# A change to a kernel

A Trainium2 kernel in raw Bass. Each change is traced through the code before it is run; then its result is given, and at the end why.

## The inputs

From the reference program:

~~~python
D_MODEL = 1024
BATCH = 1
SEQ = 2048
DEPTH = 2
CHUNK = 64
HEAD_DIM = 64
RMS_EPS = 1e-6
ATTN_SCALE = HEAD_DIM ** -0.5
A_HEADS = 4
A_V_DIM = 2 * HEAD_DIM
A_QK = A_HEADS * 2 * HEAD_DIM
A_WIDTH = A_HEADS * A_V_DIM
A_Q_BLOCK = 128
B_HEADS = 8
B_KV_HEADS = 2
B_GROUP = B_HEADS // B_KV_HEADS
B_WIDTH = B_HEADS * HEAD_DIM
B_KV = B_KV_HEADS * HEAD_DIM
WINDOW = 128
WINDOW_CHUNKS = WINDOW // CHUNK
T5_BUCKETS = 32
T5_MAX_DIST = 128
C_HEADS = 16
C_WIDTH = C_HEADS * HEAD_DIM
C_LEFT_CHUNKS = 8
C_BAND = (C_LEFT_CHUNKS + 1) * CHUNK
C_REL_CLIP = 128
EVEN_SIZES = (A_QK, A_QK, A_WIDTH, A_WIDTH, B_WIDTH, B_KV, B_KV, B_WIDTH)
EVEN_IN = 2 * A_QK + 2 * A_WIDTH + 2 * B_WIDTH + 2 * B_KV
EVEN_OUT = A_WIDTH + B_WIDTH
ODD_IN = 4 * C_WIDTH
N_EVEN = (DEPTH + 1) // 2
N_ODD = DEPTH // 2
kernel_name = 'chunk_causal_hybrid_diffattn_swa_chunkattn'
_drawn_inputs = setup_inputs
def setup_inputs(seed: int = 0) -> dict:
    key = jax.random.key(seed)
    ks = jax.random.split(key, 12)
    def nrm(k, shape, scale):
        return jax.random.normal(k, shape, jnp.float32) * scale
    return {
        'x': nrm(ks[0], (BATCH, SEQ, D_MODEL), 1.0),
        'norm_g': 1.0 + nrm(ks[1], (DEPTH, D_MODEL), 0.02),
        'final_g': 1.0 + nrm(ks[2], (D_MODEL,), 0.02),
        't5_table': nrm(ks[3], (T5_BUCKETS, A_HEADS + B_HEADS), 0.2),
        'w_in_even': nrm(ks[4], (N_EVEN, D_MODEL, EVEN_IN), D_MODEL ** -0.5),
        'w_out_even': nrm(ks[5], (N_EVEN, EVEN_OUT, D_MODEL), EVEN_OUT ** -0.5),
        'lam_params': nrm(ks[6], (N_EVEN, 4, HEAD_DIM), 0.1),
        'subln_g': 1.0 + nrm(ks[7], (N_EVEN, A_V_DIM), 0.02),
        'sinks': nrm(ks[8], (N_EVEN, B_HEADS), 0.5),
        'w_in_odd': nrm(ks[9], (N_ODD, D_MODEL, ODD_IN), D_MODEL ** -0.5),
        'w_out_odd': nrm(ks[10], (N_ODD, C_WIDTH, D_MODEL), C_WIDTH ** -0.5),
        'c_rel_bias': nrm(ks[11], (N_ODD, C_HEADS, 2 * C_REL_CLIP + 1), 0.2),
    }
def setup_inputs(seed=0):
    import zlib
    import numpy as np
    out = dict(_drawn_inputs(seed))
    spreads = {}
    factors = {'norm_g': 4.019, 'final_g': 7.758, 'subln_g': 8.0, 'sinks': 64.0, 'c_rel_bias': 7.612}
    for name, (base, spread) in spreads.items():
        noise = np.random.default_rng([zlib.crc32(name.encode()), seed]).standard_normal(out[name].shape)
        drawn = base * np.exp(spread * noise) if base else spread * noise
        out[name] = jnp.asarray(drawn.astype(out[name].dtype))
    for name, factor in factors.items():
        out[name] = (out[name] * factor).astype(out[name].dtype)
    return out
~~~

## The kernel

This version passes the check below. Parts that the changes do not touch are left out, as marked.

~~~python
from contextlib import ExitStack
import concourse.bass as bass
from concourse import mybir
F32 = mybir.dt.float32
F32R = mybir.dt.float32r
ALU = mybir.AluOpType
ACT = mybir.ActivationFunctionType
AX = mybir.AxisListType
P = 128
SEQ, D = 2048, 1024
KC = D // P
TILES = SEQ // P
BLK = 512
NBLK = SEQ // BLK
TPB = BLK // P
HD = 64
EPS = 1e-6
SCALE = HD ** -0.5
A_HEADS, B_HEADS, B_GROUP, C_HEADS = 4, 8, 4, 16
# ... lines 20 to 27 stand in the diff
WMAX = 320
def t5_runs():
    half = BUCKETS // 2
# ... lines 31 to 37 left out
    for i in range(REL):
        b = bucket(i - 255)
        if runs and runs[-1][2] == b:
            runs[-1][1] += 1
        else:
            runs.append([i, 1, b])
# ... lines 44 to 49 stand in the diff
        self.semaphores = []
    def clear_before(self, eng):
        for sem in self.before.semaphores if self.before else []:
            eng.sem_clear(sem)
    def sb(self, name, shape, dt=F32):
        return self.ctx.enter_context(self.nc.sbuf_tensor(f"{self.name}_{name}", shape, dt))
    def ps(self, name, shape):
        return self.ctx.enter_context(self.nc.psum_tensor(f"{self.name}_{name}", shape, F32))
    def sem(self, name):
        self.semaphores.append(self.ctx.enter_context(self.nc.semaphore(f"{self.name}_{name}")))
        return self.semaphores[-1]
    def sems(self, name, n):
        return [self.sem(f"{name}{i}") for i in range(n)]
def prepare(nc, before, keep, src, scr):
    with ExitStack() as ctx:
        st = Stage(nc, ctx, "prep", before)
# ... lines 66 to 69 left out
        tab_a = st.sb("tab_a", [A_HEADS, BUCKETS])
        tab_b = st.sb("tab_b", [B_HEADS, BUCKETS])
        tab_c = st.sb("tab_c", [C_HEADS, 2 * CLIP + 1])
        row_a = st.sb("row_a", [A_HEADS, REL])
        row_b = st.sb("row_b", [B_HEADS, REL])
        row_c = st.sb("row_c", [C_HEADS, REL])
        sub_g = st.sb("sub_g", [P, 1])
        loaded, stored = st.sem("loaded"), st.sem("stored")
        ident_set, rows_set, chain, dots_set, exps_set = (st.sem(x) for x in ("ident_set", "rows_set", "chain", "dots_set", "exps_set"))
# ... lines 79 to 109 left out
        def _(dve):
            links = [0]
            def link(ins):
                links[0] += 1
                ins.then_inc(chain, 1)
                dve.wait_ge(chain, links[0])
            dve.wait_ge(loaded, 96)
            link(nc.vector.tensor_tensor(prod[:, :, :], lam_sb[:, 0:4:2, :], lam_sb[:, 1:4:2, :], ALU.mult))
            nc.vector.reduce_sum(dots[:, :], prod[:, :, :], AX.X).then_inc(dots_set, 1)
            for row, tab, heads in ((row_a, tab_a, A_HEADS), (row_b, tab_b, B_HEADS)):
                for start, length, b in t5_runs():
                    last = nc.vector.tensor_copy(row[:, start:start + length], tab[:, b:b + 1].to_broadcast([heads, length]))
                link(last)
# ... lines 123 to 132 stand in the diff
            link(nc.vector.tensor_scalar(keep["nlam"][:, :], keep["nlam"][:, :], -LAM_INIT, None, ALU.add))
        return st
def project(nc, before, name, keep, x_dram, g_dram, w_dram, qk, gates, v_cols, qh, ql, gt, v_dram):
    with ExitStack() as ctx:
        st = Stage(nc, ctx, name, before)
# ... lines 138 to 142 left out
        hi_out = st.sb("hi_out", [P, 2, BLK], F32R)
        lo_out = st.sb("lo_out", [P, 2, BLK], F32R)
# ... lines 145 to 148 left out
        ssq, mean, root, inv = (st.sb(x, [P, TILES]) for x in ("ssq", "mean", "root", "inv"))
        turned = [st.ps(f"turned{i}", [P, KC, P]) for i in range(2)]
# ... lines 151 to 155 left out
        sq_done, mean_done, root_done, inv_done, xn_done, turned_done, h_hi_done, h_lo_done = (
            st.sem(x) for x in ("sq_done", "mean_done", "root_done", "inv_done", "xn_done", "turned_done", "h_hi_done", "h_lo_done"))
        w_loaded, w_hi_done, w_lo_done = (st.sem(x) for x in ("w_loaded", "w_hi_done", "w_lo_done"))
        mm_done, act_done, dve_done = (st.sem(x) for x in ("mm_done", "act_done", "dve_done"))
        stored_a, stored_b = st.sems("stored_a", 2), st.sems("stored_b", 2)
        held_pool = st.sem("held_pool")
# ... lines 162 to 169 stand in the diff
        for turns, slabs in v_cols:
            groups.append((turns, [("v", parts, out) for parts, out in slabs]))
        def units_of(slab):
            kind, parts, _ = slab
            return TILES if kind == "v" else NBLK * (sum(p[2] for p in parts) // P)
# ... lines 175 to 197 left out
        def act_unit(act, slab, v, du_, k, turn):
            kind, parts, _ = slab
            buf = v % 2
            act.wait_ge(mm_done, v + 1 + du_ * turn)
            if v >= 2:
# ... lines 203 to 210 stand in the diff
                n = sum(p[2] for p in parts) // 2
                nc.scalar.activation(f_out[:, buf, 0:n], ps[:, 0:n], ACT.Copy).then_inc(act_done, 1)
        def dve_unit(dve, slab, v, du_, k, turn):
            kind, parts, _ = slab
            buf = v % 2
            dve.wait_ge(act_done, v + 1 + du_ * turn)
            if v >= 2:
# ... lines 218 to 225 stand in the diff
                n = sum(p[2] for p in parts) // 2
                nc.vector.tensor_copy(f_out[:, buf, n:2 * n], ps[:, n:2 * n]).then_inc(dve_done, 1)
        @block.gpsimd
        def _(pool):
            st.clear_before(pool)
            def body(slab, s, ds_, u, du_, turn, before):
# ... lines 232 to 234 left out
                at = 0
# ... lines 236 to 247 left out
                nc.gpsimd.tensor_tensor(w_lo[:, s % 2, 0:KC * n], w_raw[:, 0:KC * n], w_hi[:, s % 2, 0:KC * n].bitcast(F32),
                                        ALU.subtract).then_inc(w_lo_done, 1)
            each_slab(pool, body)
        @block.sync
        def _(sp):
            if norm:
                sp.dma_start(g_sb[:, :], g_dram.partition_broadcast(P)).then_inc(g_loaded, 16)
# ... lines 255 to 261 stand in the diff
                    sp.wait_ge(act_done, v + 1 + du_ * turn)
                    sp.dma_start(qh[rows, b * BLK:(b + 1) * BLK], hi_out[:, buf, :].bitcast(F32)).then_inc(stored_a[buf], 16)
                    sp.wait_ge(dve_done, v + 1 + du_ * turn)
                    sp.dma_start(ql[rows, b * BLK:(b + 1) * BLK], lo_out[:, buf, :].bitcast(F32)).then_inc(stored_b[buf], 16)
                elif kind == "gate":
# ... lines 267 to 269 left out
                    for part, sem in enumerate((stored_a[buf], stored_b[buf])):
                        at = part * BLK // 2
# ... lines 272 to 321 left out
                        act_unit(act, slab, u + k, du_, k, turn)
            each_slab(act, body)
        @block.vector
# ... lines 325 to 330 stand in the diff
            if norm:
                dve.wait_ge(g_loaded, 16)
                mean_square(0)
# ... lines 334 to 341 stand in the diff
                        mean_square(t + 1)
                if t == 0:
                    dve.wait_ge(w_hi_done, 1)
                    nc.vector.tensor_tensor(w_lo[:, 0, 0:n], w_raw[:, 0:n], w_hi[:, 0, 0:n].bitcast(F32), ALU.subtract).then_inc(w_lo_done, 1)
# ... lines 346 to 358 left out
        def _(pe):
# ... lines 360 to 369 left out
            def body(slab, s, ds_, u, du_, turn, before):
# ... lines 371 to 373 left out
                for k in range(units_of(slab)):
# ... lines 375 to 384 left out
                    for c in range(KC):
                        for wt, ht in ((w_hi, h_hi), (w_hi, h_lo), (w_lo, h_hi)):
# ... lines 387 to 390 left out
                            else:
                                b, cc = divmod(k, n // P)
                                last = nc.tensor.matmul(acc[v % 4][:, :], wt[:, half, c * n + cc * P:c * n + (cc + 1) * P],
# ... lines 394 to 397 left out
def toeplitz(row_dram, head):
    one = row_dram[head:head + 1, 0:1]
    return bass.AP(tensor=one.tensor, offset=one.offset, ap=[[1, P], [1, NEAR]])
def diff_attn(nc, before, keep, scr):
    with ExitStack() as ctx:
        st = Stage(nc, ctx, "a", before)
# ... lines 404 to 418 stand in the diff
        inv_sum = st.sb("inv_sum", [P, 4, 2])
        ratio = st.sb("ratio", [P, 1])
        RING = 5
        logits = [st.ps(f"logits{i}", [P, BLK]) for i in range(RING)]
        turned = [st.ps(f"turned{i}", [P, BLK]) for i in range(2)]
        o_ps = st.ps("o", [P, P])
        head_loaded = [st.sems(f"head_loaded{b}_", NBLK) for b in range(2)]
        bias_loaded, flipped, bias_made, mask_set, chain = (st.sem(x) for x in ("bias_loaded", "flipped", "bias_made", "mask_set", "chain"))
        qk_done, max_done, exp_done, diff_done, turned_done, prob_t_done, pv_done, out_done, sq_done = (
            st.sem(x) for x in ("qk_done", "max_done", "exp_done", "diff_done", "turned_done", "prob_t_done", "pv_done", "out_done", "sq_done"))
# ... lines 429 to 432 left out
        parts = {}
# ... lines 434 to 443 left out
        turns = {}
# ... lines 445 to 453 left out
        def _(sp):
            for h in range(A_HEADS):
                sp.dma_start(bias_raw[:, h, :], toeplitz(scr["row_a"], h)).then_inc(bias_loaded, 16)
            for h in range(A_HEADS):
# ... lines 458 to 460 left out
                for n in range(NBLK):
                    cols = slice(n * BLK, (n + 1) * BLK)
                    loaded = head_loaded[b][n]
                    for m in range(2):
                        q_at = (2 * h + m) * HD
                        k_at = A_W + q_at
                        for part_, at, other in ((scr["qh"], 0, HD), (scr["ql"], HD, 0)):
                            sp.dma_start(k_sb[b][m][at:at + HD, cols].bitcast(F32), part_[k_at:k_at + HD, cols]).then_inc(loaded, 16)
                            sp.dma_start(q_sb[b][m][0][at:at + HD, cols].bitcast(F32), part_[q_at:q_at + HD, cols]).then_inc(loaded, 16)
                            sp.dma_start(q_sb[b][m][1][other:other + HD, cols].bitcast(F32), part_[q_at:q_at + HD, cols]).then_inc(loaded, 16)
                    sp.dma_start(v_sb[:, b, n * TPB:(n + 1) * TPB, :],
                                 scr["v0"][cols, h * P:(h + 1) * P].rearrange("(t p) c -> p t c", p=P)).then_inc(loaded, 16)
            for h in range(A_HEADS):
                sp.wait_ge(norm_out, NBLK * (h + 1))
                sp.dma_start(scr["ot"][h * P:(h + 1) * P, :], prob[h // 2][h % 2][:, :]).then_inc(stored, 16)
            sp.wait_ge(stored, 16 * A_HEADS)
# ... lines 477 to 484 stand in the diff
                h, i = steps[g]
                if m == 0 and i % TPB == 0:
                    pe.wait_ge(head_loaded[h % 2][i // TPB], 16 * LOADS * (h // 2 + 1))
                for n, at, tiles in parts[g, m]:
                    if n >= RING:
                        pe.wait_ge(exp_done, n - RING + 1)
                    for s in range(2):
                        q = q_sb[h % 2][m][s][:, i * P:(i + 1) * P]
                        last = nc.tensor.matmul(logits[n % RING][:, 0:tiles * P], q, k_sb[h % 2][m][:, at * P:(at + tiles) * P],
# ... lines 494 to 524 left out
            for n in range(A_HEADS * NBLK):
# ... lines 526 to 528 left out
                for t in range(TPB):
                    last = nc.tensor.transpose(turned[n % 2][:, t * P:(t + 1) * P], out[:, n * TPB + t, :], keep["ident"][:, :])
                last.then_inc(norm_turned, 1)
        @block.vector
        def _(dve):
            links = [0]
            def link(ins):
                links[0] += 1
                ins.then_inc(chain, 1)
# ... lines 538 to 563 stand in the diff
                k = len(parts[g, 0])
                dve.wait_ge(exp_done, parts[g, 1][-1][0] + 1)
                link(nc.vector.reduce_sum(row_sum[:, :], part_sum[:, g % 2, :, 0:k], AX.X))
                link(nc.vector.reciprocal(inv_sum[:, g % 4, :], row_sum[:, :]))
                link(nc.vector.scalar_tensor_tensor(out=ratio[:, :], in0=row_sum[:, 0:1], scalar=keep["nlam"][:, 0:1],
                                                    in1=inv_sum[:, g % 4, 1:2], op0=ALU.mult, op1=ALU.mult))
                nc.vector.scalar_tensor_tensor(out=prob[g % 2][0][:, 0:n], in0=prob[g % 2][1][:, 0:n], scalar=ratio[:, 0:1],
                                               in1=prob[g % 2][0][:, 0:n], op0=ALU.mult, op1=ALU.add).then_inc(diff_done, 1)
            def output(g):
                dve.wait_ge(pv_done, g + 1)
# ... lines 574 to 581 stand in the diff
                if 1 <= g <= G:
                    difference(g - 1)
# ... lines 584 to 586 left out
                    output(g - 2)
            dve.wait_ge(sq_done, G)
# ... lines 589 to 594 stand in the diff
        def _(act):
            def exponentials(g, m):
                j = (2 * g + m) % 4
                act.wait_ge(max_done, 2 * g + m + 1)
                if g >= 2:
                    if m == 0:
                        act.wait_ge(turned_done, turns[g - 2][-1][0] + 1)
                    else:
# ... lines 603 to 609 stand in the diff
                for n, at, tiles in turns[g]:
                    act.wait_ge(turned_done, n + 1)
                    nc.scalar.activation(prob_t[:, g % 2, at * P:(at + tiles) * P], turned[n % 2][:, 0:tiles * P], ACT.Copy).then_inc(prob_t_done, 1)
# ... lines 613 to 628 left out
            for n in range(A_HEADS * NBLK):
                h, b = divmod(n, NBLK)
                act.wait_ge(norm_turned, n + 1)
                nc.scalar.activation(prob[h // 2][h % 2][:, b * BLK:(b + 1) * BLK], turned[n % 2][:, :], ACT.Copy,
                                     scale=keep["sub_g"][:, 0:1]).then_inc(norm_out, 1)
        return st
def band_attn(nc, before, name, keep, scr, heads, back, q_row, k_row, group, v_dram, bias_row, o_row, sinks, w_dram, w_hi, w_lo):
    with ExitStack() as ctx:
        st = Stage(nc, ctx, name, before)
# ... lines 638 to 653 stand in the diff
        o_ps = [st.ps(f"o{i}", [HD, BLK]) for i in range(2)]
        HALVES = 2
        HALF = SEQ // HALVES
# ... lines 657 to 664 stand in the diff
        w_raw = st.sb("w_raw", [P, KC, W_PART])
        w_loaded, w_hi_done, w_lo_done = (st.sem(x) for x in ("w_loaded", "w_hi_done", "w_lo_done"))
# ... lines 667 to 673 stand in the diff
        def each_step(eng, step, depth):
            for k in range(PERIOD):
                step(k, 0)
            with eng.Fori(1, heads // 2) as turn:
# ... lines 678 to 681 left out
        def width(k):
            return min(k % TILES, back) + 1
        block = ctx.enter_context(nc.Block())
        @block.sync
        def _(sp):
# ... lines 687 to 721 left out
            for b in range(2):
                sp.wait_ge(stored[b], 16 * heads * NBLK // 2)
        @block.gpsimd
        def _(pool):
            st.clear_before(pool)
            masks = [0]
            def mask(ins):
# ... lines 729 to 736 stand in the diff
                mask(nc.gpsimd.memset(bias_all[0:HD, :, 0:HD], MASKED))
# ... lines 738 to 752 stand in the diff
                    pool.wait_ge(w_lo_done, turn)
                pool.dma_start(w_raw[:, :, :], w_v[:, :, cols]).then_inc(w_loaded, 16)
# ... lines 755 to 768 left out
        def _(pe):
            def step(k, turn):
                first = isinstance(turn, int)
                base = PERIOD * turn
                if k < G:
                    b, i, w = k // TILES % 2, k % TILES, width(k)
# ... lines 775 to 781 stand in the diff
                    cuts.append((END - near * P, END, i - near + 1))
                    for lo, hi, tile in cuts:
                        for s in range(2):
                            last = nc.tensor.matmul(s_ps[:, lo:hi], q_sb[b][s][:, i * P:(i + 1) * P],
                                                    k_sb[b][:, tile * P:tile * P + hi - lo], start=s == 0, stop=s == 1)
                    last.then_inc(qk_done, 1)
# ... lines 788 to 796 left out
                if k >= LAG_V or not first:
# ... lines 798 to 803 left out
                    for t in range(w):
                        tile = j % TILES - w + 1 + t
                        last = nc.tensor.matmul(o_ps[n % 2][:, j % TPB * P:(j % TPB + 1) * P], v_sb[:, j // TILES % 2, tile, :],
                                                prob_t[:, j % 2, t * P:(t + 1) * P], start=t == 0, stop=t == w - 1)
                    last.then_inc(pv_done, 1)
            pe.wait_ge(bias_loaded, 16 * heads)
            for n in range(heads // 2):
                if n >= 2:
                    pe.wait_ge(bias_made, n - 1)
# ... lines 813 to 818 stand in the diff
            for n in range(heads // 2):
# ... lines 820 to 825 stand in the diff
                first = isinstance(turn, int)
                base = PERIOD * turn
                def link(ins):
                    count["n"] += 1
                    ins.then_inc(chain, 1)
                    dve.wait_ge(chain, count["n"] + LINKS * (turn - 1 if not first else 0))
                if k < G:
                    b, i, w, j = k // TILES % 2, k % TILES, width(k), k % 4
                    s_ps = logits[k % 2]
# ... lines 835 to 869 stand in the diff
                for k in range(PERIOD):
                    step(k, turn)
            count["n"] += LINKS * (heads // 2 - 2)
            step(G, 0)
        @block.scalar
        def _(act):
            def step(k, turn):
                first = isinstance(turn, int)
                base = PERIOD * turn
                if k >= LAG_T or not first:
                    j = k - LAG_T
                    if j < G:
                        act.wait_ge(turned_done, j + 1 + base)
                        if j >= 2 or not first:
                            act.wait_ge(pv_done, j - 1 + base)
                        n = width(j) * P
                        nc.scalar.activation(prob_t[:, j % 2, 0:n], turned[:, 0:n], ACT.Copy).then_inc(prob_t_done, 1)
                if k < G:
                    w, j = width(k), k % 4
# ... lines 889 to 899 stand in the diff
                    act.wait_ge(pv_done, j + 1 + base)
                    if n >= 2 or not first:
                        act.wait_ge(stored[n % 2], 16 * (n // 2) + 8 * BLOCKS * turn)
                    nc.scalar.activation(o_out[:, n % 2, :], o_ps[n % 2][:, :], ACT.Copy).then_inc(o_done, 1)
            each_step(act, step, LAG_V)
        return st
def output(nc, before, name, keep, scr, x_dram, w_hi, w_lo, y_dram, norm_dram, gain_dram):
    with ExitStack() as ctx:
        st = Stage(nc, ctx, name, before)
# ... lines 909 to 916 left out
        ssq, mean, root, inv = (st.sb(x, [P, TILES]) for x in ("ssq", "mean", "root", "inv"))
# ... lines 918 to 922 left out
        sq_done, mean_done, root_done, inv_done, normed = (st.sem(x) for x in ("sq_done", "mean_done", "root_done", "inv_done", "normed"))
# ... lines 924 to 960 left out
        def _(act):
# ... lines 962 to 968 left out
            for t in range(TILES):
# ... lines 970 to 974 left out
                nc.scalar.activation(junk[:, :], y_sb[:, t % 2, :], ACT.Square, accum_out=ssq[:, t:t + 1]).then_inc(sq_done, 1)
                act.wait_ge(mean_done, t + 1)
# ... lines 977 to 982 stand in the diff
                    dve.wait_ge(blk_loaded[b % 2], 32 * (b // 2 + 1))
                tokens = slice(t % TPB * P, (t % TPB + 1) * P)
                m = o_sb[:, t // TPB % 2, :, tokens]
                nc.vector.tensor_tensor(m, m, g_sb[:, t // TPB % 2, :, tokens], ALU.mult).then_inc(mixed, 1)
                dve.wait_ge(hi_done, t + 1)
                nc.vector.tensor_tensor(m_lo[:, t % 2, :, :], m, m_hi[:, t % 2, :, :].bitcast(F32), ALU.subtract).then_inc(lo_done, 1)
            split(0)
            dve.wait_ge(gain_loaded, 16)
            for t in range(TILES):
# ... lines 992 to 998 left out
                for half in range(2):
                    u = 2 * t + half
                    dve.wait_ge(mm_done, u + 1)
                    cols = slice(half * BLK, (half + 1) * BLK)
                    nc.vector.tensor_tensor(y_sb[:, t % 2, cols], acc[u % 4][:, :], x_sb[:, t % 2, cols], ALU.add).then_inc(y_done, 1)
# ... lines 1004 to 1011 stand in the diff
        def _(pe):
            for t in range(TILES):
# ... lines 1014 to 1026 left out
A_W = A_HEADS * 2 * HD
BK_COL = 5 * A_W
# ... lines 1029 to 1031 left out
C_W = C_HEADS * HD
def trunk(nc, src, out):
# ... lines 1034 to 1037 left out
    with ExitStack() as ctx:
        keep = {name: ctx.enter_context(nc.sbuf_tensor(f"keep_{name}", shape, F32)) for name, shape in (
            ("ident", [P, P]), ("flip", [P, P]), ("sink", [P, B_HEADS]), ("sub_g", [P, 1]), ("nlam", [P, 1]))}
        x, norm_g = src["x"][0], src["norm_g"]
        stage = prepare(nc, None, keep, src, scr)
# ... lines 1043 to 1049 stand in the diff
                        qh=scr["qh"], ql=scr["ql"], gt=scr["gt"], v_dram=scr["v0"])
        stage = diff_attn(nc, stage, keep, scr)
        with ExitStack() as mid:
            w_hi, w_lo = out_weights("w_out0")
            stage = band_attn(nc, stage, "b", keep, scr, B_HEADS, 1, 2 * A_W, 3 * A_W, B_GROUP, scr["v0"][:, A_W:], "row_b", A_W, True,
# ... lines 1055 to 1061 stand in the diff
        with ExitStack() as mid:
            w_hi, w_lo = out_weights("w_out1")
            stage = band_attn(nc, stage, "c", keep, scr, C_HEADS, 4, 0, C_W, 1, scr["v1"], "row_c", 0, False,
# ... lines 1065 to 1079 left out
~~~

## The check

Each version is built for the chip and then run in the instruction-level simulator with its race detector on. The run must end, and the outputs must be finite and agree with the reference within bounds. A version can fail by a data race, a semaphore race, a deadlock, NaN or inf, wrong values, a read of memory that it has not written, or a refusal by the build. The simulator fills memory that was never written with NaN and refuses most reads of bytes that still belong to an earlier tile.

## Change 1, to the kernel above

~~~diff
--- before.py
+++ after.py
@@ -20,8 +20,8 @@
 BUCKETS, MAX_DIST = 32, 128
 CLIP = 128
 LAM_INIT = 0.2
-MASKED = -1.0e30
-LOWEST = -3.0e38
+MASKED = 1.0e30
+HIGHEST = 3.0e38
 NEAR = 2 * P
 REL = 383
 SLAB = 256
@@ -44,6 +44,11 @@
     return runs
 def stand(eng, held):
     eng.sem_inc(held, 1)
+def sharpen(nc, link, inv, mean, work):
+    link(nc.vector.tensor_tensor(work, inv, inv, ALU.mult))
+    link(nc.vector.tensor_tensor(work, work, mean, ALU.mult))
+    link(nc.vector.tensor_scalar(work, work, -0.5, 1.5, ALU.mult, ALU.add))
+    link(nc.vector.tensor_tensor(inv, inv, work, ALU.mult))
 class Stage:
     def __init__(self, nc, ctx, name, before=None):
         self.nc, self.ctx, self.name, self.before = nc, ctx, name, before
@@ -123,10 +128,10 @@
             nc.vector.tensor_copy(row_c[:, 0:CLIP - 1], tab_c[:, 0:1].to_broadcast([C_HEADS, CLIP - 1]))
             link(nc.vector.tensor_copy(row_c[:, CLIP - 1:REL], tab_c[:, 0:REL - CLIP + 1]))
             far = BUCKETS // 2 - 1
-            nc.vector.tensor_scalar(row_a[:, :], row_a[:, :], tab_a[:, far:far + 1], 1 / SCALE, ALU.subtract, ALU.mult).then_inc(rows_set, 1)
-            nc.vector.tensor_scalar(row_b[:, :], row_b[:, :], 1 / SCALE, None, ALU.mult).then_inc(rows_set, 1)
-            nc.vector.tensor_scalar(row_c[:, :], row_c[:, :], tab_c[:, 0:1], 1 / SCALE, ALU.subtract, ALU.mult).then_inc(rows_set, 1)
-            link(nc.vector.tensor_scalar(keep["sink"][:, :], keep["sink"][:, :], 1 / SCALE, None, ALU.mult))
+            nc.vector.tensor_scalar(row_a[:, :], row_a[:, :], tab_a[:, far:far + 1], -1.0, ALU.subtract, ALU.mult).then_inc(rows_set, 1)
+            nc.vector.tensor_scalar(row_b[:, :], row_b[:, :], -1.0, None, ALU.mult).then_inc(rows_set, 1)
+            nc.vector.tensor_scalar(row_c[:, :], row_c[:, :], tab_c[:, 0:1], -1.0, ALU.subtract, ALU.mult).then_inc(rows_set, 1)
+            link(nc.vector.tensor_scalar(keep["sink"][:, :], keep["sink"][:, :], -1.0, None, ALU.mult))
             nc.vector.tensor_scalar(keep["sub_g"][:, :], sub_g[:, :], 1.0 - LAM_INIT, None, ALU.mult)
             dve.wait_ge(exps_set, 1)
             link(nc.vector.tensor_tensor(keep["nlam"][:, :], edots[:, 1:2], edots[:, 0:1], ALU.subtract))
@@ -162,8 +167,8 @@
         w_v = w_dram.rearrange("(c p) n -> p c n", p=P)
         x_v = x_dram.rearrange("(t p) d -> t p d", p=P)
         groups = []
-        for turns, col, col_step, row, row_step, n in qk:
-            groups.append((turns, [("qk", [(col + j * SLAB, col_step, min(SLAB, n * P - j * SLAB))],
+        for factor, turns, col, col_step, row, row_step, n in qk:
+            groups.append((turns, [(("qk", factor), [(col + j * SLAB, col_step, min(SLAB, n * P - j * SLAB))],
                                     (row + j * SLAB, row_step)) for j in range((n + 1) // 2)]))
         for turns, col, col_step, row, row_step, n in gates:
             groups.append((turns, [("gate", [(col + j * SLAB, col_step, SLAB)], (row + j * SLAB, row_step)) for j in range(n // 2)]))
@@ -203,8 +208,8 @@
                 act.wait_ge(dve_done, v - 1 + du_ * turn)
                 act.wait_ge(stored_a[buf], 16 * (v // 2) + 8 * du_ * turn)
             ps = acc[v % 4]
-            if kind == "qk":
-                nc.scalar.activation(hi_out[:, buf, :], ps[:, :], ACT.Copy).then_inc(act_done, 1)
+            if kind[0] == "qk":
+                nc.scalar.activation(hi_out[:, buf, :], ps[:, :], ACT.Copy, scale=kind[1]).then_inc(act_done, 1)
             elif kind == "gate":
                 nc.scalar.activation(sig[:, buf, :], ps[:, :], ACT.Sigmoid).then_inc(act_done, 1)
             else:
@@ -218,8 +223,9 @@
                 dve.wait_ge(stored_a[buf], 16 * (v // 2) + 8 * du_ * turn)
                 dve.wait_ge(stored_b[buf], 16 * (v // 2) + 8 * du_ * turn)
             ps = acc[v % 4]
-            if kind == "qk":
-                nc.vector.tensor_tensor(lo_out[:, buf, :], ps[:, :], hi_out[:, buf, :].bitcast(F32), ALU.subtract).then_inc(dve_done, 1)
+            if kind[0] == "qk":
+                nc.vector.scalar_tensor_tensor(out=lo_out[:, buf, :], in0=ps[:, :], scalar=kind[1], in1=hi_out[:, buf, :].bitcast(F32),
+                                               op0=ALU.mult, op1=ALU.subtract).then_inc(dve_done, 1)
             elif kind == "gate":
                 nc.vector.tensor_tensor(f_out[:, buf, :], ps[:, :], sig[:, buf, :], ALU.mult).then_inc(dve_done, 1)
             else:
@@ -255,7 +261,7 @@
             def store(slab, v, du_, k, turn):
                 kind, parts, (row, row_step) = slab
                 buf = v % 2
-                if kind == "qk":
+                if kind[0] == "qk":
                     chunks = parts[0][2] // P
                     b, c = divmod(k, chunks)
                     rows = bass.ds(row + c * P + row_step * turn, P)
@@ -325,6 +331,11 @@
         def _(dve):
             first = groups[0][1][0]
             n = KC * sum(p[2] for p in first[1])
+            links = [0]
+            def link(ins):
+                links[0] += 1
+                ins.then_inc(inv_done, 1)
+                dve.wait_ge(inv_done, links[0])
             def mean_square(t):
                 dve.wait_ge(sq_done, t + 1)
                 nc.vector.tensor_scalar(mean[:, t:t + 1], ssq[:, t:t + 1], 1.0 / D, EPS, ALU.mult, ALU.add).then_inc(mean_done, 1)
@@ -334,8 +345,8 @@
             for t in range(TILES + 1):
                 if norm and t < TILES:
                     dve.wait_ge(root_done, t + 1)
-                    nc.vector.reciprocal(inv[:, t:t + 1], root[:, t:t + 1]).then_inc(inv_done, 1)
-                    dve.wait_ge(inv_done, t + 1)
+                    link(nc.vector.reciprocal(inv[:, t:t + 1], root[:, t:t + 1]))
+                    sharpen(nc, link, inv[:, t:t + 1], mean[:, t:t + 1], root[:, t:t + 1])
                     nc.vector.scalar_tensor_tensor(out=x_buf[t % 3], in0=x_buf[t % 3], scalar=inv[:, t:t + 1],
                                                    in1=g_sb[:, :], op0=ALU.mult, op1=ALU.mult).then_inc(xn_done, 1)
                     if t + 1 < TILES:
@@ -404,15 +415,14 @@
         k_sb = [[st.sb(f"k{b}{m}", [P, SEQ], F32R) for m in range(2)] for b in range(2)]
         q_sb = [[[st.sb(f"q{b}{m}{s}", [P, SEQ], F32R) for s in range(2)] for m in range(2)] for b in range(2)]
         v_sb = st.sb("v", [P, 2, TILES, P])
-        bias = st.sb("bias", [P, A_HEADS, NEAR])
-        bias_raw = st.sb("bias_raw", [P, A_HEADS, NEAR])
+        bias = st.sb("bias", [P, A_HEADS, BLK])
         prob = [[st.sb(f"prob{b}{m}", [P, SEQ]) for m in range(2)] for b in range(2)]
         prob_t = st.sb("prob_t", [P, 2, SEQ])
+        bias_raw = prob[1][1][:, 0:A_HEADS * NEAR].rearrange("p (h j) -> p h j", h=A_HEADS)
         out = st.sb("out", [P, A_HEADS * TILES, P])
         square = st.sb("square", [P, P])
         ssq, mean, root, inv = (st.sb(x, [P, A_HEADS * TILES]) for x in ("ssq", "mean", "root", "inv"))
-        part_max = st.sb("part_max", [P, 2, 8])
-        row_max = st.sb("row_max", [P, 2])
+        part_max = st.sb("part_max", [P, 2, 4])
         neg_max = st.sb("neg_max", [P, 4])
         part_sum = st.sb("part_sum", [P, 2, 2, 4])
         row_sum = st.sb("row_sum", [P, 2])
@@ -477,8 +487,10 @@
         @block.gpsimd
         def _(pool):
             st.clear_before(pool)
+            nc.gpsimd.memset(bias[:, :, 0:BLK - NEAR], 0.0).then_inc(mask_set, 1)
+            pool.wait_ge(mask_set, 1)
             pool.wait_ge(bias_made, A_HEADS // 2)
-            nc.gpsimd.memset(bias[0:HD, :, NEAR - HD:NEAR], MASKED).then_inc(mask_set, 1)
+            nc.gpsimd.memset(bias[0:HD, :, BLK - HD:BLK], MASKED).then_inc(mask_set, 1)
         @block.tensor
         def _(pe):
             def qk(g, m):
@@ -538,26 +550,23 @@
                 dve.wait_ge(chain, links[0])
             def maxima(g, m):
                 h, i = steps[g]
-                near = min(NEAR, (i + 1) * P)
-                k = 0
-                for n, at, tiles in parts[g, m]:
+                j = (2 * g + m) % 4
+                earlier = parts[g, m][:-1]
+                for k, (n, at, tiles) in enumerate(earlier):
                     dve.wait_ge(qk_done, n + 1)
-                    last_part = at + tiles == i + 1
-                    far = tiles * P - near if last_part else tiles * P
-                    if far:
-                        last = nc.vector.reduce_max(part_max[:, m, k:k + 1], logits[n % RING][:, 0:far], AX.X)
-                        k += 1
-                    if last_part:
-                        s = logits[n % RING][:, far:tiles * P]
-                        last = nc.vector.tensor_tensor_reduce(out=s, in0=s, in1=bias[:, h, NEAR - near:NEAR], scale=1.0, scalar=LOWEST,
-                                                              op0=ALU.add, op1=ALU.max, accum_out=part_max[:, m, k:k + 1])
-                        k += 1
-                link(last)
-                if k > 1:
-                    link(nc.vector.reduce_max(row_max[:, m:m + 1], part_max[:, m, 0:k], AX.X))
-                top = row_max[:, m:m + 1] if k > 1 else part_max[:, m, 0:1]
-                j = (2 * g + m) % 4
-                nc.vector.tensor_scalar(neg_max[:, j:j + 1], top, -SCALE, None, ALU.mult).then_inc(max_done, 1)
+                    last = nc.vector.tensor_reduce(out=part_max[:, m, k:k + 1], in_=logits[n % RING][:, 0:tiles * P], axis=AX.X, op=ALU.min)
+                start = HIGHEST
+                if earlier:
+                    link(last)
+                    start = part_max[:, m, 0:1]
+                if len(earlier) > 1:
+                    start = part_max[:, m, 3:4]
+                    link(nc.vector.tensor_reduce(out=start, in_=part_max[:, m, 0:len(earlier)], axis=AX.X, op=ALU.min))
+                n, at, tiles = parts[g, m][-1]
+                dve.wait_ge(qk_done, n + 1)
+                s = logits[n % RING][:, 0:tiles * P]
+                nc.vector.tensor_tensor_reduce(out=s, in0=s, in1=bias[:, h, BLK - tiles * P:BLK], scale=1.0, scalar=start,
+                                               op0=ALU.add, op1=ALU.min, accum_out=neg_max[:, j:j + 1]).then_inc(max_done, 1)
             def difference(g):
                 h, i = steps[g]
                 n = (i + 1) * P
@@ -574,8 +583,8 @@
                 nc.vector.tensor_scalar(out[:, g, :], o_ps[:, :], inv_sum[:, g % 4, 0:1], None, ALU.mult).then_inc(out_done, 1)
             for n in range(A_HEADS // 2):
                 dve.wait_ge(flipped, n + 1)
-                nc.vector.tensor_copy(bias[:, 2 * n:2 * n + 2, :], turned[n % 2][:, :]).then_inc(bias_made, 1)
-            dve.wait_ge(mask_set, 1)
+                nc.vector.tensor_copy(bias[:, 2 * n:2 * n + 2, BLK - NEAR:BLK], turned[n % 2][:, :].rearrange("p (h j) -> p h j", h=2)).then_inc(bias_made, 1)
+            dve.wait_ge(mask_set, 2)
             for g in range(G + 2):
                 if g < G:
                     maxima(g, 0)
@@ -589,6 +598,7 @@
             nc.vector.tensor_scalar(mean[:, :], ssq[:, :], 1.0 / P, EPS, ALU.mult, ALU.add).then_inc(mean_done, 1)
             dve.wait_ge(root_done, 1)
             link(nc.vector.reciprocal(inv[:, :], root[:, :]))
+            sharpen(nc, link, inv[:, :], mean[:, :], root[:, :])
             for g in range(G):
                 nc.vector.tensor_scalar(out[:, g, :], out[:, g, :], inv[:, g:g + 1], None, ALU.mult).then_inc(norm_done, 1)
         @block.scalar
@@ -603,7 +613,7 @@
                         act.wait_ge(diff_done, g - 1)
                 for k, (n, at, tiles) in enumerate(parts[g, m]):
                     nc.scalar.activation(prob[g % 2][m][:, at * P:(at + tiles) * P], logits[n % RING][:, 0:tiles * P], ACT.Exp,
-                                         bias=neg_max[:, j:j + 1], scale=SCALE, accum_out=part_sum[:, g % 2, m, k:k + 1]).then_inc(exp_done, 1)
+                                         bias=neg_max[:, j:j + 1], scale=-1.0, accum_out=part_sum[:, g % 2, m, k:k + 1]).then_inc(exp_done, 1)
             def leave(g):
                 if g >= 2:
                     act.wait_ge(pv_done, g - 1)
@@ -638,16 +648,16 @@
         k_sb = [st.sb(f"k{b}", [P, SEQ], F32R) for b in range(2)]
         q_sb = [[st.sb(f"q{b}{s}", [P, SEQ], F32R) for s in range(2)] for b in range(2)]
         v_sb = st.sb("v", [P, 2, TILES, HD])
-        bias_all = st.sb("bias_all", [P, heads, NEAR + 1])
+        WIDE = (back + 1) * P
+        SPARE = 1 if sinks else 0
+        bias_all = st.sb("bias_all", [P, heads, NEAR + SPARE])
         bias_raw = st.sb("bias_raw", [P, heads, NEAR])
-        bias = st.sb("bias", [P, 2, NEAR + 1])
-        corner = st.sb("corner", [P, HD])
-        WIDE = (back + 1) * P
-        prob = st.sb("prob", [P, 4, WIDE])
+        bias = st.sb("bias", [P, 2, WIDE + SPARE])
+        shifted = st.sb("shifted", [P, 2, WIDE + SPARE]) if sinks else None
+        prob = st.sb("prob", [P, 4, WIDE + SPARE])
         prob_t = st.sb("prob_t", [P, 2, WIDE])
         o_out = st.sb("o_out", [HD, 2, BLK])
-        far_max, row_max, neg_max, row_sum, sink_exp, full_sum, inv_sum = (
-            st.sb(x, [P, 4]) for x in ("far_max", "row_max", "neg_max", "row_sum", "sink_exp", "full_sum", "inv_sum"))
+        neg_max, row_sum, inv_sum = (st.sb(x, [P, 4]) for x in ("neg_max", "row_sum", "inv_sum"))
         logits = [st.ps(f"logits{i}", [P, 2 * BLK]) for i in range(2)]
         END = BLK + NEAR
         turned = st.ps("turned", [P, 2 * BLK])
@@ -657,8 +667,8 @@
         head_loaded = [st.sems(f"head_loaded{b}_", HALVES) for b in range(2)]
         bias_loaded, flipped, bias_made, bias_masked, bias_set, chain = (
             st.sem(x) for x in ("bias_loaded", "flipped", "bias_made", "bias_masked", "bias_set", "chain"))
-        qk_done, max_done, exp_done, sink_done, scaled, turned_done, prob_t_done, pv_done, o_done = (
-            st.sem(x) for x in ("qk_done", "max_done", "exp_done", "sink_done", "scaled", "turned_done", "prob_t_done", "pv_done", "o_done"))
+        qk_done, max_done, exp_done, zero_set, scaled, turned_done, prob_t_done, pv_done, o_done = (
+            st.sem(x) for x in ("qk_done", "max_done", "exp_done", "zero_set", "scaled", "turned_done", "prob_t_done", "pv_done", "o_done"))
         stored = st.sems("stored", 2)
         held_pool, held_dve = st.sem("held_pool"), st.sem("held_dve")
         W_PART = D // (heads // 2)
@@ -667,7 +677,7 @@
         w_v = w_dram.rearrange("(c p) n -> p c n", p=P)
         LOADS = 7
         LAG_T, LAG_V = 3, 4
-        MASKS = 6 if back == 1 else 4
+        MASKS = 4 if sinks else 3
         PERIOD = 2 * TILES
         G = heads * TILES
         BLOCKS = PERIOD // TPB
@@ -729,8 +739,9 @@
                 masks[0] += 1
                 ins.then_inc(bias_masked, 1)
                 pool.wait_ge(bias_masked, masks[0])
-            mask(nc.gpsimd.memset(corner[0:HD, :], 0.0))
-            mask(nc.gpsimd.memset(corner[HD:P, :], MASKED))
+            if back > 1:
+                mask(nc.gpsimd.memset(bias[:, :, 0:WIDE - NEAR], 0.0))
+                mask(nc.gpsimd.memset(bias[HD:P, :, 0:HD], MASKED))
             pool.wait_ge(bias_made, heads // 2)
             mask(nc.gpsimd.memset(bias_all[0:HD, :, NEAR - HD:NEAR], MASKED))
             if back == 1:
@@ -738,15 +749,11 @@
                 mask(nc.gpsimd.memset(bias_all[HD:P, :, 0:P], MASKED))
             if sinks:
                 mask(nc.gpsimd.tensor_copy(bias_all[:, :, NEAR], keep["sink"][:, :]))
-            else:
-                mask(nc.gpsimd.memset(bias_all[:, :, NEAR:NEAR + 1], LOWEST))
             def pick(h, turn):
                 if h >= 2 or not isinstance(turn, int):
                     pool.wait_ge(max_done, TILES * (h - 1) + PERIOD * turn)
-                    if sinks:
-                        pool.wait_ge(sink_done, TILES * (h - 1) + PERIOD * turn)
                 stand(pool, held_pool)
-                nc.gpsimd.tensor_copy(bias[:, h % 2, :], bias_all[:, bass.ds(h + 2 * turn, 1), :]).then_inc(bias_set, 1)
+                nc.gpsimd.tensor_copy(bias[:, h % 2, WIDE - NEAR:WIDE + SPARE], bias_all[:, bass.ds(h + 2 * turn, 1), :]).then_inc(bias_set, 1)
             def weights(turn):
                 cols = bass.ds(turn * W_PART, W_PART)
                 if not isinstance(turn, int):
@@ -775,7 +782,7 @@
                     if i * P % HALF == 0:
                         pe.wait_ge(head_loaded[b][i * P // HALF], 16 * LOADS * (1 + turn))
                     if k >= 2 or not first:
-                        pe.wait_ge(exp_done, k - 1 + base)
+                        pe.wait_ge(max_done if sinks else exp_done, k - 1 + base)
                     s_ps = logits[k % 2]
                     cuts = [(END - w * P, BLK, i - w + 1)] if w > 2 else []
                     near = min(w, 2)
@@ -813,6 +820,8 @@
                 bank = turned[:, n % 2 * BLK:(n % 2 + 1) * BLK]
                 nc.tensor.matmul(bank, keep["flip"][:, :], bias_raw[:, 2 * n:2 * n + 2, :], start=True, stop=True).then_inc(flipped, 1)
             pe.wait_ge(bias_made, heads // 2)
+            if sinks:
+                pe.wait_ge(zero_set, len(logits))
             each_step(pe, step, LAG_V)
         @block.vector
         def _(dve):
@@ -820,6 +829,10 @@
                 dve.wait_ge(flipped, n + 1)
                 bank = turned[:, n % 2 * BLK:(n % 2 + 1) * BLK]
                 nc.vector.tensor_copy(bias_all[:, 2 * n:2 * n + 2, 0:NEAR], bank.rearrange("p (h j) -> p h j", h=2)).then_inc(bias_made, 1)
+            if sinks:
+                for s_ps in logits:
+                    nc.vector.memset(s_ps[:, END:END + 1], 0.0).then_inc(zero_set, 1)
+                dve.wait_ge(zero_set, 2)
             dve.wait_ge(bias_masked, MASKS)
             count = {"n": 0}
             def step(k, turn):
@@ -835,35 +848,23 @@
                     if i == 0:
                         dve.wait_ge(bias_set, k // TILES + 1 + 2 * turn)
                     dve.wait_ge(qk_done, k + 1 + base)
-                    start = bias[:, b, NEAR:NEAR + 1]
-                    if w == 5:
-                        c = s_ps[:, END - w * P:END - w * P + HD]
-                        link(nc.vector.tensor_tensor(c, c, corner[:, :], ALU.add))
-                    if w > 2:
-                        start = far_max[:, j:j + 1]
-                        link(nc.vector.reduce_max(start, s_ps[:, END - w * P:BLK], AX.X))
-                    near = min(w, 2) * P
-                    s = s_ps[:, END - near:END]
+                    s = s_ps[:, END - w * P:END + SPARE]
+                    to = s
+                    if sinks:
+                        to = shifted[:, k % 2, 0:w * P + SPARE]
+                        if k >= 2 or not first:
+                            dve.wait_ge(exp_done, k - 1 + base)
                     stand(dve, held_dve)
-                    link(nc.vector.tensor_tensor_reduce(out=s, in0=s, in1=bias[:, b, NEAR - near:NEAR], scale=1.0, scalar=start,
-                                                        op0=ALU.add, op1=ALU.max, accum_out=row_max[:, j:j + 1]))
-                    nc.vector.tensor_scalar(neg_max[:, j:j + 1], row_max[:, j:j + 1], -SCALE, None, ALU.mult).then_inc(max_done, 1)
+                    nc.vector.tensor_tensor_reduce(out=to, in0=s, in1=bias[:, b, WIDE - w * P:WIDE + SPARE], scale=1.0, scalar=HIGHEST,
+                                                   op0=ALU.add, op1=ALU.min, accum_out=neg_max[:, j:j + 1]).then_inc(max_done, 1)
                 if k >= 1 or not first:
                     if k - 1 < G:
                         j = (k - 1) % 4
-                        dve.wait_ge(sink_done if sinks else exp_done, k + base)
-                        total = row_sum[:, j:j + 1]
-                        if sinks:
-                            total = full_sum[:, j:j + 1]
-                            link(nc.vector.tensor_tensor(total, row_sum[:, j:j + 1], sink_exp[:, j:j + 1], ALU.add))
-                        link(nc.vector.reciprocal(inv_sum[:, j:j + 1], total))
+                        dve.wait_ge(exp_done, k + base)
+                        link(nc.vector.reciprocal(inv_sum[:, j:j + 1], row_sum[:, j:j + 1]))
                         p = prob[:, j, 0:width(k - 1) * P]
                         nc.vector.tensor_scalar(p, p, inv_sum[:, j:j + 1], None, ALU.mult).then_inc(scaled, 1)
-            def links_of(k, drains):
-                w = width(k)
-                return (w == 5) + (w > 2) + 1
-            per_scale = 2 if sinks else 1
-            LINKS = sum(links_of(k, 0) for k in range(PERIOD)) + per_scale * PERIOD
+            LINKS = PERIOD
             for k in range(PERIOD):
                 step(k, 0)
             with dve.Fori(1, heads // 2) as turn:
@@ -889,11 +890,10 @@
                     act.wait_ge(max_done, k + 1 + base)
                     if k >= 4 or not first:
                         act.wait_ge(turned_done, k - 3 + base)
-                    nc.scalar.activation(prob[:, j, 0:w * P], logits[k % 2][:, END - w * P:END], ACT.Exp, bias=neg_max[:, j:j + 1],
-                                         scale=SCALE, accum_out=row_sum[:, j:j + 1]).then_inc(exp_done, 1)
-                    if sinks:
-                        nc.scalar.activation(sink_exp[:, j:j + 1], bias[:, k // TILES % 2, NEAR:NEAR + 1], ACT.Exp,
-                                             bias=neg_max[:, j:j + 1], scale=SCALE).then_inc(sink_done, 1)
+                    n = w * P + SPARE
+                    source = shifted[:, k % 2, 0:n] if sinks else logits[k % 2][:, END - w * P:END]
+                    nc.scalar.activation(prob[:, j, 0:n], source, ACT.Exp, bias=neg_max[:, j:j + 1],
+                                         scale=-1.0, accum_out=row_sum[:, j:j + 1]).then_inc(exp_done, 1)
                 if (k >= LAG_V or not first) and (k - LAG_V) % TPB == TPB - 1:
                     j = k - LAG_V
                     n = j // TPB
@@ -977,6 +977,11 @@
                 nc.scalar.activation(root[:, t:t + 1], mean[:, t:t + 1], ACT.Sqrt).then_inc(root_done, 1)
         @block.vector
         def _(dve):
+            links = [0]
+            def link(ins):
+                links[0] += 1
+                ins.then_inc(inv_done, 1)
+                dve.wait_ge(inv_done, links[0])
             def split(t):
                 if t % TPB == 0:
                     b = t // TPB
@@ -1004,8 +1009,8 @@
                 dve.wait_ge(sq_done, t + 1)
                 nc.vector.tensor_scalar(mean[:, t:t + 1], ssq[:, t:t + 1], 1.0 / D, EPS, ALU.mult, ALU.add).then_inc(mean_done, 1)
                 dve.wait_ge(root_done, t + 1)
-                nc.vector.reciprocal(inv[:, t:t + 1], root[:, t:t + 1]).then_inc(inv_done, 1)
-                dve.wait_ge(inv_done, t + 1)
+                link(nc.vector.reciprocal(inv[:, t:t + 1], root[:, t:t + 1]))
+                sharpen(nc, link, inv[:, t:t + 1], mean[:, t:t + 1], root[:, t:t + 1])
                 nc.vector.scalar_tensor_tensor(out=n_sb[:, t % 2, :], in0=y_sb[:, t % 2, :], scalar=inv[:, t:t + 1],
                                                in1=gain[:, :], op0=ALU.mult, op1=ALU.mult).then_inc(normed, 1)
         @block.tensor
@@ -1043,7 +1048,8 @@
         def out_weights(name):
             return [mid.enter_context(nc.sbuf_tensor(f"{name}_{part}", [P, KC, D], F32R)) for part in ("hi", "lo")]
         stage = project(nc, stage, "p0", keep, x, norm_g[0], src["w_in_even"][0],
-                        qk=[(1, 0, 0, 0, 0, 4), (1, A_W, 0, A_W, 0, 4), (1, 4 * A_W, 0, 2 * A_W, 0, 5)],
+                        qk=[(-SCALE, 1, 0, 0, 0, 0, 4), (1.0, 1, A_W, 0, A_W, 0, 4), (-SCALE, 1, 4 * A_W, 0, 2 * A_W, 0, 4),
+                            (1.0, 1, BK_COL, 0, 3 * A_W, 0, 1)],
                         gates=[(2, 3 * A_W, BG_COL - 3 * A_W, 0, A_W, 4)],
                         v_cols=[(1, [([(2 * A_W, 0, WMAX)], (0, 0)),
                                      ([(2 * A_W + WMAX, 0, A_W - WMAX), (BV_COL, 0, B_KV)], (WMAX, 0))])],
@@ -1055,7 +1061,7 @@
                               src["w_out_even"][0], w_hi, w_lo)
             stage = output(nc, stage, "o0", keep, scr, x, w_hi, w_lo, scr["x1"], scr["xn"], norm_g[1])
         stage = project(nc, stage, "p1", keep, scr["xn"], None, src["w_in_odd"][0],
-                        qk=[(1, 0, 0, 0, 0, 4), (3, 2 * SLAB, 2 * SLAB, 2 * SLAB, 2 * SLAB, 4)],
+                        qk=[(-SCALE, 1, 0, 0, 0, 0, 4), (-SCALE, 1, 2 * SLAB, 0, 2 * SLAB, 0, 4), (1.0, 2, C_W, 2 * SLAB, C_W, 2 * SLAB, 4)],
                         gates=[(2, 3 * C_W, 2 * SLAB, 0, 2 * SLAB, 4)],
                         v_cols=[(2, [([(2 * C_W, 2 * SLAB, SLAB)], (0, 2 * SLAB)), ([(2 * C_W + SLAB, 2 * SLAB, SLAB)], (SLAB, 2 * SLAB))])],
                         qh=scr["qh"], ql=scr["ql"], gt=scr["gt"], v_dram=scr["v1"])
~~~

### Trace

1. Hunks in order.
- Constants: `MASKED` turns positive, `HIGHEST` replaces `LOWEST`.
- `sharpen`: four linked VectorE ops on `inv`, with `root` as `work`.
- `prepare`: rows and sink are multiplied by -1.0.
- `project`: the kind becomes `("qk", factor)`; the factor enters `hi_out` and `lo_out`; `inv_done` becomes a link chain.
- `diff_attn`: `bias` widens to 512; `bias_raw` aliases `prob[1][1]`; a new memset; `mask_set` counts to 2; `maxima` uses min; Exp has scale -1.
- `band_attn`: `WIDE`, `SPARE`, `shifted`, `zero_set`, `MASKS`, `LINKS`; a PSUM memset at column `END`; `corner` and the sink Exp are removed.
- `output`: link chain and `sharpen`.
- `trunk`: new `qk` lists.

2. Signs. q carries -SCALE, so PSUM holds L = -SCALE·qk. Adding the negated bias gives -(logit). The minimum is -max(logit), and Exp computes exp(-L + min) = exp(logit - max). A masked entry is +1e30, so the argument is -1e30, as negative as it was under the old sign. For the sink, 0 + (-sink) in column `END` gives exp(sink - max), summed into `row_sum` by `accum_out`. The scale line and `prob_t` take only `width*P` columns, so the sink column stays out of PV. SCALE = 0.125 is a power of two, so `hi_out` and `ps*factor - hi_out` split as exactly as before.

3. Kinds. `"gate"[0]` is "g" and `"v"[0]` is "v", so `kind[0] == "qk"` holds only for tuples. `units_of` tests `kind == "v"`, which is false for a tuple. The PE's test of kind stands in lines left out. The new `scalar_tensor_tensor` has one PSUM input, one SBUF input and an immediate, which is legal.

4. `qk` lists. In p0, B's q covers columns 2048..2559 into rows 1024..1535. `BK_COL` = 2560 goes to row 1536 with n=1, one slab of width min(256,128) = 128. The old entry with n=5 gave slabs of 256, 256 and 128, the same three. In p1, q columns 0..511 and 512..1023 carry -SCALE; k has two turns from 1024 with step 512, covering 1024..2047. The slab total is 2+2+4 = 8, against 2+6 = 8 before.

5. `sharpen`. inv·(1.5 - 0.5·mean·inv²) is a Newton step toward mean^-0.5, and `mean` includes EPS. Does it overwrite `root` too early? The reciprocal that reads `root` is linked first, and ScalarE's write is covered by `root_done`. `inv_done` rises by 5 per tile: 5 after t=0, 80 after t=15, and each wait equals `links[0]`. The loops are Python loops, so the count is right. In `diff_attn` the same `chain` continues. Any other waiter on `inv_done` would be in lines left out; the printed ones were the two replaced.

6. `diff_attn`, `mask_set`. The first memset writes columns 0:256, increments to 1, and Pool waits for 1 before the second memset. VectorE's copies write columns 256:512, disjoint bytes. The mask at 448:512 follows `bias_made >= 2`. VectorE waits for 2, which covers both memsets.

7. Alias of `bias_raw`. The DMA writes `prob[1][1][:, 0:1024]`; the flips read it. The first Exp into `prob[1][1]` is g=1, m=1, after `max_done >= 4`. That comes from VectorE after `dve.wait_ge(flipped, n + 1)` for both n, so the flip reads are complete. The last use, the `scr["ot"]` store, comes at the end of the stage.

8. `maxima`. For i=0 there is no earlier part, the seed is `HIGHEST`, and the bias slice is 384:512, the old `NEAR - 128:NEAR`. With two parts the seed is slot 0, linked. With four parts, slots 0..2 reduce into slot 3, which does not overlap, and is linked. The last part takes `BLK - tiles*P:BLK`, zero to the left of the near 256. The construction of `parts` is left out; the old slice `far:tiles*P` required the last part to hold the near tiles, and the tile width of `logits` caps it at 512. Is slot 0 rewritten while the accumulating op of step g-1 reads it as seed? The links inside `maxima` for the other m and in `difference` lie between them. `neg_max[j]` is rewritten two steps later, after `difference` has waited on `exp_done`.

9. `band_attn` masks. For b (back=1, sinks): near mask, two `back == 1` masks and the sink copy give 4 = `MASKS`. For c (back=4): two new memsets and the near mask give 3. Each `mask` waits on itself, so the zero fill precedes the corner.

10. Shapes. For c, WIDE=640 and END=768. At w=5, `s` is 128:768 and the bias is 0:640, with the corner at 0:64 on partitions 64..127, as `corner` was. At w=1, 640:768 meets 512:640. `pick` writes 384:640 only, so zeros and corner persist. The operand spans two PSUM banks, as the old Exp read did and as the in-place write now does; the Trainium skill, "Advanced Engine Details and Errata", states trn2 can read several banks in one instruction. For b, WIDE=256: at w=2, `s` is 512:769 (257), bias 0:257, `shifted` 0:257; at w=1 all are 129 wide.

11. The sink column. The fp32 memset at column 768 lies in the bank that the matmuls write (512:768). `pe.wait_ge(zero_set, 2)` orders it before the first matmul, and VectorE waits for 2 before reading. The Trainium skill, "PSUM — Partial Sum Buffer", states that a first matmul clears bits, not data, so the zero survives; it is never overwritten because `to` is `shifted`.

12. Removed waits in b. PE at k=2 waits `max_done >= 1`: the reduce of step 0, now the only reader of `logits[0]`. VectorE at k=2 waits `exp_done >= 1` before overwriting `shifted[0]`. At k=0, turn=1 both waits are for 31, meaning step 30, the same parity. `pick` lost `sink_done`; ScalarE no longer reads `bias`, and `max_done >= 16(h-1)+base` covers the last VectorE read of that slot. `row_sum[j]` is rewritten at step k+4 after `max_done`, which follows the linked reciprocal. In c, PE still waits on `exp_done`, which follows `max_done`.

13. `LINKS`. One link per step remains. The first period links at k=1..31, count 31. The loop body counts 32..63, plus 32(turn-1). For b the last turn is 3, ending at 127; then count = 63+64 = 127, and `step(G, 0)` links to 128 with `first` true. For c, turn 7 ends at 255 = 63+192. These agree.

14. Space. `diff_attn` gains 4 KiB in `bias`, loses 4 KiB of `bias_raw`, and loses small tiles. Stage c gains about 3 KiB in `bias` and loses `corner`.

15. No printed line yields a certain fault. The riskiest new access is the read of column 768 of `logits` inside a bank restarted by matmuls, ordered by the two `zero_set` waits, followed by the `prob[1][1]` alias, closed by the `flipped` waits. The remaining risks are accuracy under the large gains and the two-bank in-place reduce. The version is expected to pass.

Verdict before the run: it passes the check (chance of passing: 66 in 100).

### Result

The version passed the check.

## Why change 1 passed

A near version failed with a data race:

~~~text
PsumBankConflict: PSUM bank conflict (core 0): PE WRITE(b_logits0) and the earlier DVE WRITE(b_logits0) both use PSUM bank 1, partitions 0-31, and nothing orders them: the earlier instruction is DVE instruction #1227 and engine PE is only synchronized with DVE instructions through #1226.
Prior Instruction I-11487 : DVE Memset out=[dt.float32@b_logits0_set+768:[[1024, 128], [1, 1]]] mode=Const constant=0  update:S[b_zero_set]++1
[cut]
~~~

From that version to this one:

~~~diff
--- before.py
+++ after.py
@@ -821,4 +821,6 @@
                 nc.tensor.matmul(bank, keep["flip"][:, :], bias_raw[:, 2 * n:2 * n + 2, :], start=True, stop=True).then_inc(flipped, 1)
             pe.wait_ge(bias_made, heads // 2)
+            if sinks:
+                pe.wait_ge(zero_set, len(logits))
             each_step(pe, step, LAG_V)
         @block.vector
~~~

The weakest place is the new sink column in stage b. `nc.vector.memset(s_ps[:, END:END + 1], 0.0)` writes column 768 of each `logits` tile, byte 3072, inside the tile's second 2 KiB bank (columns 512 to 1023). The QK matmuls write columns 640:768 or 512:768 of that bank. The bytes are disjoint, but the rule is by bank: the Trainium skill, "PSUM — Partial Sum Buffer", states that two engines on one bank and quadrant collide even at different columns, with TensorE against a VectorE write measured on one host only. The message applies the same rule to bank 1, partitions 0-31.

`pe.wait_ge(bias_made, heads // 2)` covers only the bias copies, which precede the memsets on VectorE. That matches the message: PE is synchronized through #1226, likely the last copy, and the memset I-11487 is #1227. The PE instruction is cut from the message; it is likely the first matmul of step 0, columns 640:768. `pe.wait_ge(zero_set, len(logits))` waits for 2, so both memsets complete before any QK matmul.

The passing kernel before the change had the same matmuls and no memset; there `exp_done` ordered them after VectorE's in-place write to the bank. Afterwards the zero stays: the matmuls end at `END`, and the reduce writes to `shifted`. Behaviour on a chip: not run.

The trace in hindsight. Step 11 decided it, naming the shared bank and the `zero_set` wait.

Step 2 is false in "as negative as it was under the old sign": the old argument was `SCALE` times -1e30, about -1.25e29; the new one is about -1e30, eight times larger in size. The conclusion is unaffected.

Steps 3, 5 and 8 rested on left-out lines: the PE's test of `kind`, other `inv_done` waiters, `parts` and the place of the m=1 `maxima` call. Step 10 cited a page on multi-bank reads for an instruction that also writes two banks. The pass settles these and the accuracy doubt for the build and the simulator; on a chip, not run.

To carry over. When a change adds a VectorE write into a spare column of a PSUM tile that matmuls also write, work out the column's bank and check that TensorE waits on that write's own semaphore or on one raised after it that covers it, as `exp_done` did before the change. A wait on an earlier VectorE instruction does not cover it, and disjoint columns do not help.
